# A change to a kernel

A Trainium2 kernel in raw Bass. Each change is traced through the code before it is run; then its result is given, and at the end why.

## The inputs

From the reference program:

~~~python
D_MODEL = 1024
BATCH = 1
SEQ = 256
DEPTH = 1
PLE_DIM = 256
D_FF = 2816
EPS = 1e-6
ATT_HEADS = 8
ATT_HEAD_DIM = 64
KV_LATENT = 128
IDX_HEADS = 8
IDX_HEAD_DIM = 64
TOPK_MAX = 256
Q_BLOCK = 128
ATT_SCALE = ATT_HEAD_DIM ** -0.5
IDX_W_SCALE = (IDX_HEADS ** -0.5) * (IDX_HEAD_DIM ** -0.5)
REL_BUCKETS = 32
REL_MAX_DIST = 128
HG_HEADS = 4
HG_KEY_DIM = 128
HG_VAL_DIM = 128
CHUNK = 64
ATT_WIDTH = ATT_HEADS * ATT_HEAD_DIM
IDX_Q_WIDTH = IDX_HEADS * IDX_HEAD_DIM
HG_KW = HG_HEADS * HG_KEY_DIM
HG_VW = HG_HEADS * HG_VAL_DIM
IN_SPLITS = (ATT_WIDTH, KV_LATENT, IDX_Q_WIDTH, IDX_HEAD_DIM, IDX_HEADS, HG_KW, HG_KW, HG_VW, HG_VW, D_MODEL, D_MODEL)
N_IN = sum(IN_SPLITS)
SSD_EXPAND = 2
SSD_INNER = SSD_EXPAND * D_MODEL
SSD_HEAD_DIM = 64
SSD_HEADS = SSD_INNER // SSD_HEAD_DIM
SSD_GROUPS = 4
SSD_HPG = SSD_HEADS // SSD_GROUPS
SSD_STATE = 128
SSD_CONV = 4
SSD_XBC = SSD_INNER + 2 * SSD_GROUPS * SSD_STATE
SCONV_DIM = D_MODEL
SCONV_K = 3
IN_DIM = sum(IN_SIZES)
def setup_inputs(seed=0):
    out = dict(first_inputs(seed))
    for name, value in second_inputs(seed + 1).items():
        if name != "x":
            out[name + "_2"] = value
    return out
def setup_inputs(seed=0):
    import zlib
    import numpy as np
    out = dict(_drawn_inputs(seed))
    spreads = {}
    factors = {'kv_norm_g': 3.156,
     'b_gate': 8.0,
     'ffn2_post_g': 3.496,
     'ple_pre_g': 4.611,
     'ssd_conv_b_2': 8.0,
     'd_skip_2': 3.402,
     'ssd_norm_w_2': 3.984,
     'norm_ffn_w_2': 2.725}
    for name, (base, spread) in spreads.items():
        noise = np.random.default_rng([zlib.crc32(name.encode()), seed]).standard_normal(out[name].shape)
        drawn = base * np.exp(spread * noise) if base else spread * noise
        out[name] = __import__('jax').numpy.asarray(drawn.astype(out[name].dtype))
    for name, factor in factors.items():
        out[name] = (out[name] * factor).astype(out[name].dtype)
    return out
~~~

## The kernel

This version passes the check below. Parts that the changes do not touch are left out, as marked.

~~~python
from contextlib import ExitStack
import math
import numpy as np
import concourse.bass as bass
from concourse import mybir
F32 = mybir.dt.float32
F32R = mybir.dt.float32r
U32 = mybir.dt.uint32
ALU = mybir.AluOpType
ACT = mybir.ActivationFunctionType
AX = mybir.AxisListType
P = 128
T = 256
NT = T // P
D = 1024
# ... lines 16 to 19 left out
HEADS, HEAD_DIM, LATENT = 8, 64, 128
# ... lines 21 to 34 left out
RING = 3
# ... lines 36 to 45 left out
BASE = {}
N_UNITS = 0
for _name, _n in PARTS:
    BASE[_name] = N_UNITS
# ... lines 50 to 63 left out
NREL = 384
# ... lines 65 to 67 left out
    at, out = 0, {}
# ... lines 69 to 72 left out
def in_series():
    out = {}
    def add(name, members):
        before = 0
# ... lines 77 to 79 left out
    turned = ["_n0", "_n1", "_m1", "_n2", "_n3", "_n4", "_m2", "_n5"]
# ... lines 81 to 97 left out
def build(nc, stream, small, consts, bgate, posts, xin, pin, out):
    ctx = ExitStack()
    with ctx:
        sems = {}
        series = SERIES
        def S(name):
            name = series.get(name, (name, 0))[0]
            if name not in sems:
                sems[name] = ctx.enter_context(nc.semaphore(name))
            return sems[name]
        def W(name, n):
            return S(name), n + series.get(name, (name, 0))[1]
# ... lines 110 to 117 left out
        post = sb("post", [P, D])
# ... lines 119 to 121 left out
        st = sb("st", [P, 64])
        half = sb("half", [P, 8])
        ps = ctx.enter_context(nc.psum_tensor("ps", [P, 8, 512], F32))
# ... lines 125 to 130 left out
        ident = C("ident")
# ... lines 132 to 134 left out
        def at(phase, name, shape, dt=F32, over=None):
            size = 4 * int(np.prod(shape[1:]))
            off = top.get(phase, 0) if over is None else over
            if over is None:
                top[phase] = off + size
                assert off + size <= room, (phase, name, off + size, room)
            t = nc.alloc_sbuf_tensor_at(f"{phase}_{name}", shape, dt, offset=base + off)
            return t
        def here(phase):
            return top.get(phase, 0)
        def scratch(phase):
            return at(phase, "hn", [P, NT, D])
        hn_f = scratch("f")
        sil = at("f", "sil", [P, NT, FCH])
        prod = at("f", "prod", [P, NT, FCH])
        hTh = at("f", "hTh", [P, 2, T], F32R)
        hTl = at("f", "hTl", [P, 2, T], F32R)
# ... lines 152 to 157 stand in the diff
        hn_m = scratch("m")
        qiT = at("m", "qiT", [P, PAIRS, T])
# ... lines 160 to 168 left out
        ybh = at("m", "ybh", [P, 4, T], F32R)
        ybl = at("m", "ybl", [P, 4, T], F32R)
        yah = at("m", "yah", [P, 4, T], F32R)
        yal = at("m", "yal", [P, 4, T], F32R)
        gates = at("m", "gates", [P, NT, D])
        gates_a = [vv, sgh]
# ... lines 175 to 190 left out
        lg = [nc.alloc_sbuf_tensor_at("m_lg0", [P, HEADS, P], F32, offset=base + qa_at),
              at("m", "lg1", [P, HEADS, T], over=r_at + 2 * 8192)]
        pT = at("m", "pT", [P, NT, HEADS, P], over=r_at + 3 * 8192)
        relu = [hn_m[:, 0, 0:384].rearrange("p (a b) -> p a b", a=3), hn_m[:, 0, 512:896].rearrange("p (a b) -> p a b", a=3)]
        hn_s = scratch("s")
# ... lines 196 to 215 left out
        rscr = nc.dram_tensor("rel_scratch", (HEADS, NREL), F32).ap()
# ... lines 217 to 220 left out
        def _(sp):
# ... lines 222 to 243 left out
            for t in range(NT):
                sp.wait_ge(*W("final_ready", t + 1))
                sp.dma_start(out[t * P:(t + 1) * P, :], hn_f[:, t, :]).then_inc(S("out_written"), 16)
            sp.wait_ge(*W("out_written", 16 * NT))
        @block.gpsimd
        def _(pool):
            count = [0]
            def link(ins):
                count[0] += 1
# ... lines 253 to 261 stand in the diff
                link(pool.tensor_scalar(st[:, a:b], st[:, a:b], f / width, f * EPS, ALU.mult, ALU.add))
                pool.tensor_tensor(st[:, a:b], st[:, a:b], half[:, 0:b - a], ALU.pow).then_inc(S(name), 1)
            def rstd(n, a, scale=1.0):
                for t in range(NT):
# ... lines 266 to 276 stand in the diff
            pool.tensor_tensor(st[:, 8:12], st[:, 8:12], half[:, 0:4], ALU.pow).then_inc(S("rstd_kv"), 1)
# ... lines 278 to 281 left out
            src = rscr[:, 0:T]
            src = bass.AP(tensor=src.tensor, offset=src.offset, ap=[[1, P], [NREL, HEADS], [1, T]])
            pool.dma_start(bias[:, :, :], src).then_inc(S("bias_loaded"), 16)
            for t in range(NT):
# ... lines 286 to 301 stand in the diff
            rstd("n6", 0)
        @block.tensor
        def _(pe):
            drained = {}
            def take(banks, by):
                for b in banks:
                    for name, n in drained.get(b, []):
                        pe.wait_ge(*W(name, n))
                    drained[b] = by
                return banks
            def begin(u, reg=None):
                pe.wait_ge(*W("lo_ready", u + 1))
            def three(o, a, b, start, stop, swap=False):
                (ah, al), (bh, bl) = a, b
                pe.matmul(o, ah, bh, start=start, stop=False)
                pe.matmul(o, ah, bl, start=False, stop=False)
                return pe.matmul(o, al, bh, start=False, stop=stop)
            def w(slot, a, b):
                return whi[slot][:, a:b], wlo[slot][:, a:b]
            def acts(hl, k, t=None):
                hi, lo = hl
                if t is None:
# ... lines 324 to 330 stand in the diff
                    if t and early:
                        ins.then_inc(S(early), 1)
                    if t and between:
# ... lines 334 to 339 stand in the diff
                    if n == nk - 1 and bias_row is not None:
# ... lines 341 to 350 stand in the diff
                s = u % RING
                for j in range(2):
                    for k in range(KD):
                        if ready and j == 0:
                            pe.wait_ge(*W(ready, k + 1))
                        c = k * 256 + j * P
                        ins = three(ps[:, bank, j * T:(j + 1) * T], w(s, c, c + P), acts(yT, k), k == 0, k == KD - 1)
                ins.then_inc(S("unit_used"), 1)
            def turn_pair(j, bank, ready, src, name):
                take([bank], [(f"ylo_{name}", 2 * (j + 1))])
                if ready:
                    pe.wait_ge(*W(*ready))
# ... lines 363 to 380 left out
            def turn_half(half_, banks, ready, src, name):
                turn_pair(2 * half_, banks[0], ready, src, name)
                turn_pair(2 * half_ + 1, banks[1], None, src, name)
            def ffn(f):
                u0 = BASE[f"ffn{f}"]
                name = NET_NORM[f]
                acc, gu, tr = [4, 5, 6, 7], [0, 1], 2
                TRN = S(f"tr_done{f}")
                def up(s, half_, banks, between=None):
                    for t in range(NT):
# ... lines 391 to 396 stand in the diff
                    return ins
                def turn_hidden():
                    for k in range(2):
                        for t in range(NT):
                            ins = pe.transpose(ps[:, tr, (k * NT + t) * P:(k * NT + t + 1) * P],
                                               prod[:, t, k * P:(k + 1) * P], ident)
                    ins.then_inc(TRN, 1)
                def down(s, first, between=None):
# ... lines 405 to 412 left out
                    ins.then_inc(S("unit_used"), 1)
                def last_down(s):
# ... lines 415 to 422 left out
                    ins.then_inc(S("unit_used"), 1)
# ... lines 424 to 426 left out
                def step(c, s0, first, between=None):
# ... lines 428 to 440 left out
                    down((s0 + 2) % RING, first, between)
                halves = {1: [("x_loaded0", 16), ("x_loaded1", 16)], 2: [("h_n2", 2), ("h_n2", 4)],
                          3: [("h_n5", 2), ("h_n5", 4)]}[f]
# ... lines 444 to 450 stand in the diff
                begin(u0 + 1)
                up((u0 + 1) % RING, 1, [4, 6])
                take(gu, [])
                take([tr], [])
                take(acc, [({1: "h_n1", 2: "h_n3", 3: "h_n6"}[f], {1: 2, 2: 4, 3: 2}[f])])
# ... lines 456 to 460 left out
                pe.wait_ge(*W("lo_ready", u0 + FFN_UNITS))
# ... lines 462 to 484 left out
            ins.then_inc(S("unit_used"), 1)
# ... lines 486 to 495 left out
            def level(n):
# ... lines 497 to 505 left out
                bs = take([4, 5], [("level_out", n + 1)])
# ... lines 507 to 532 left out
            banks = {("g_h", 0): ([2, 3], [("gh_out", 2)]), ("gate_b", 0): ([0, 1], [("gate_b_out", 2)]),
                     ("gate_b", 2): ([2, 3], [("gate_b_out", 4)]), ("gate_a", 0): ([6, 7], [("gate_a_out", 2)])}
            for n, (part, m) in enumerate(BETWEEN):
                level(n + 1)
                if m % 2 == 0:
                    bs = take(*banks[part, m])
# ... lines 539 to 553 left out
            def latent_queries(n):
                bs = take([4, 5], [("ql_out", 2 * (n + 1))])
# ... lines 556 to 564 left out
            bs = take([2, 3], [("gate_a_out", 4)])
# ... lines 566 to 568 left out
            for t in range(NT):
# ... lines 570 to 573 left out
                ins.then_inc(S("ybT_done"), 1)
            def logits(qt):
                nk = (qt + 1) * P
                for n in range(4):
                    b = take([4 + n], [("lg_out", 4 * qt + n + 1)])[0]
                    for r in range(2):
                        o, hd = ps[:, b, r * T:r * T + nk], 2 * n + r
                        pe.matmul(o, qlat[:, hd, qt * P:(qt + 1) * P], kvT[:, 0, 0:nk], start=True, stop=False)
                        ins = pe.matmul(o, C("flip"), bias[:, hd, T - nk:T], start=False, stop=True)
# ... lines 583 to 604 stand in the diff
                    for kt in range(qt + 1):
                        ins = pe.matmul(ps[:, b, :], ckvn[:, kt, :],
# ... lines 607 to 612 stand in the diff
                    a = HEAD_DIM * (hd % 2)
# ... lines 614 to 633 stand in the diff
                     {0: (1, [2, 3], ("ma_out", 8), hn_m, "m1")})
            ffn(2)
            u = BASE["ple_proj"]
            begin(u)
# ... lines 638 to 650 stand in the diff
            for part in ("s_c", "s_x", "s_b"):
# ... lines 652 to 654 left out
            for j in range(2):
                bs = take([2 * j, 2 * j + 1], [("gb_out", 2 * (j + 1))])
# ... lines 657 to 665 left out
            ins.then_inc(S("unit_used"), 1)
            for n in range(12):
# ... lines 668 to 676 left out
                elif n >= 4:
                    q, t = (n - 4) // 2, (n - 4) % 2
                    b = take([2 + n % 2], [("xdt_out", n - 3)])[0]
                    pe.wait_ge(*W("xs_ready", 4 * q + 4))
# ... lines 681 to 683 left out
            def sums_ahead(q):
                bs = take([4, 5], [("seg_sub", 8 * (q + 1)), ("cross_exp", 2 * (q + 1))])
# ... lines 686 to 701 left out
            def keys_by_queries(g, b):
                take([b], [("cb_out", 3 * (g + 1))])
# ... lines 704 to 714 stand in the diff
                    sums_ahead(q + 1)
# ... lines 716 to 731 left out
            bs = take([0, 1], [("ga_out", 2)])
# ... lines 733 to 751 left out
        def _(act):
            done = [0]
            count = [0]
            def link(ins):
                count[0] += 1
                ins.then_inc(S("act_chain"), 1)
                act.wait_ge(*W("act_chain", count[0]))
            def hi(u, slot):
                act.activation(whi[slot][:, :], raw[slot][:, :], ACT.Copy).then_inc(S("hi_ready"), 1)
            def through(part, n):
                act.wait_ge(*W("unit_used", BASE[part] + n))
            def ahead(n):
                while done[0] < min(n, N_UNITS):
                    u = done[0]
                    act.wait_ge(*W(f"raw_loaded{u % RING}", 16 * (u // RING + 1)))
                    if u >= RING:
                        act.wait_ge(*W("unit_used", u - RING + 1))
                    hi(u, u % RING)
                    done[0] += 1
            cur = [hn_f]
            def junk(t):
                return cur[0][:, t, :]
            def turned(n, g, banks, halves=(0, 1)):
                for f in range(4 * halves[0], 4 * halves[-1] + 4):
                    if f % 2 == 0:
                        act.wait_ge(*W(f"nT_{n}", f // 2 + 1))
                    src = ps[:, banks[f // 2], (f % 2) * T:(f % 2 + 1) * T]
                    sc = 1.0 if g is None else M(g)[:, f:f + 1]
                    act.activation(yTh[:, f, :], src, ACT.Copy, scale=sc).then_inc(S(f"yhi_{n}"), 1)
            def ffn(f):
                u0 = BASE[f"ffn{f}"]
# ... lines 783 to 819 left out
            def post_sums(part, units, n):
                for t in range(NT):
# ... lines 822 to 825 left out
                    act.activation(junk(t), ps[:, 4 + 2 * t:6 + 2 * t, :].rearrange("p a b -> p (a b)"), ACT.Square,
                                   accum_out=st[:, 2 + t:3 + t]).then_inc(S(f"ss_{n}"), 1)
# ... lines 828 to 844 left out
            act.activation(st[:, 40:48], st[:, 40:48], ACT.Exp).then_inc(S("lb_exp"), 1)
            act.activation(M("a_log"), M("a_log"), ACT.Exp).then_inc(S("alog_exp"), 1)
            def both(t):
                return t.rearrange("p a b -> p (a b)")
            def project(part, name, dst, fn, b):
                for m in range(2):
                    through(part, m + 1)
                    act.activation(both(dst[:, 2 * m:2 * m + 2, :]), ps[:, b + m, :], fn).then_inc(S(f"{name}_out"), 1)
# ... lines 853 to 857 left out
            for t in range(NT):
                through("kv", 1)
                act.activation(hn_m[:, t, 0:LATENT], ps[:, t, 0:LATENT], ACT.Square,
                               accum_out=st[:, 8 + t:9 + t]).then_inc(S("ss_kv"), 1)
                act.activation(hn_m[:, t, LATENT:LATENT + 64], ps[:, t, LATENT:LATENT + 64], ACT.Square,
                               accum_out=st[:, 10 + t:11 + t]).then_inc(S("ss_kv"), 1)
            act.wait_ge(*W("rel_done", 1))
            act.activation(rel8[:, :], ps[0:HEADS, 3, 0:NREL], ACT.Copy).then_inc(S("rel_ready"), 1)
# ... lines 866 to 869 left out
            act.activation(both(kvT[:, :, :]), ps[:, 2, :], ACT.Copy).then_inc(S("kvT_out"), 1)
# ... lines 871 to 878 left out
            for n in range(2):
                for hd in range(4 * n, 4 * n + 4):
                    act.wait_ge(*W("dots_done", hd + 1))
                    if hd >= 2:
                        act.wait_ge(*W("score_acc", 2 * (hd - 1)))
# ... lines 884 to 891 stand in the diff
                if n == 0:
                    through("i_h", 2)
                    for t in range(NT):
                        act.activation(vv[:, t, :], ps[:, t, :], ACT.Copy).then_inc(S("ih_out"), 1)
# ... lines 896 to 904 left out
            for t in range(NT):
                act.wait_ge(*W("hg_o", t + 1))
                act.activation(on[:, t, 512:1024], ps[:, t, :], ACT.Square).then_inc(S("osq_ready"), 1)
# ... lines 908 to 918 left out
            ahead(BASE["gate_a"] + 3 + RING)
            for t in range(NT):
                act.wait_ge(*W("ybT_done", t + 1))
                act.activation(ybh[:, :, t * P:(t + 1) * P], ps[:, 6 + t, :].rearrange("p (a b) -> p a b", a=4),
                               ACT.Copy, scale=M("hg_norm")).then_inc(S("ybh_ready"), 1)
# ... lines 924 to 953 stand in the diff
            turned("m1", None, (0, 1, 2, 3), (1,))
            ahead(BASE["w_out"] + 3 + RING)
            cur[0] = hn_f
            post_sums("w_out", 4, "p1")
            turned("n2", "g_ffn2", IN_NET)
            norm_sums("n2", (4, 4))
            ahead(BASE["w_out"] + 4 + RING)
            act.wait_ge(*W("p_loaded", 16))
            act.activation(pTh[:, :, :], praw[:, :, :], ACT.Copy).then_inc(S("pTh_ready"), 1)
# ... lines 963 to 970 left out
            for j in range(2):
                for t in range(NT):
# ... lines 973 to 975 left out
                    else:
                        through("ple_gate", 2 * (j + 1))
                    act.activation(pgate[:, t, j * 512:(j + 1) * 512], ps[:, 4 + 2 * t + j, :], ACT.Sigmoid,
                                   scale=st[:, t:t + 1]).then_inc(S("pg_out"), 1)
                if j == 0:
# ... lines 981 to 987 stand in the diff
            turned("n4", "g_mix2", (0, 1, 2, 3))
            ahead(BASE["ple_gate"] + 4 + RING)
            w3 = M("sconv_w")
            for n in range(4):
                through("s_c", n + 1)
                act.activation(both(cx[:, 2 * n:2 * n + 2, :]), ps[:, 4 + n, :], ACT.Copy).then_inc(S("s_c_out"), 1)
# ... lines 994 to 1016 left out
            def conv_silu(n):
                act.wait_ge(*W("conv_out", 2 * (n + 1)))
                dst = xs[:, 2 * n:2 * n + 2, :] if n < 8 else bc[:, 2 * n - 16:2 * n - 14, :]
                act.activation(both(dst), both(cvt[:, n % 2, :, :]), ACT.Silu).then_inc(S("xs_ready"), 2)
            for n in range(12):
                through("xbc", n + 1)
                if n >= 2:
                    act.wait_ge(*W("xs_ready", 2 * (n - 1)))
# ... lines 1025 to 1087 left out
        def _(dve):
            done = [0]
            count = [0]
            def link(ins):
                count[0] += 1
                ins.then_inc(S("dve_chain"), 1)
                dve.wait_ge(*W("dve_chain", count[0]))
# ... lines 1095 to 1097 left out
            def through(part, n):
                dve.wait_ge(*W("unit_used", BASE[part] + n))
            def ahead(n):
                while done[0] < min(n, N_UNITS):
                    u = done[0]
                    dve.wait_ge(*W("hi_ready", u + 1))
                    lo(u, u % RING)
                    done[0] += 1
# ... lines 1106 to 1110 left out
            def turned(n, g, banks, halves=(0, 1)):
                for f in range(4 * halves[0], 4 * halves[-1] + 4):
                    src = ps[:, banks[f // 2], (f % 2) * T:(f % 2 + 1) * T]
                    if f % 2 == 0:
                        dve.wait_ge(*W(f"yhi_{n}", f + 2))
                    if g is None:
                        ins = dve.tensor_tensor(yTl[:, f, :], src, f32(yTh[:, f, :]), ALU.subtract)
                    else:
                        ins = dve.scalar_tensor_tensor(yTl[:, f, :], src, M(g)[:, f:f + 1], f32(yTh[:, f, :]),
                                                       ALU.mult, ALU.subtract)
                    ins.then_inc(S(f"ylo_{n}"), 1)
            def ffn(f):
                u0 = BASE[f"ffn{f}"]
# ... lines 1124 to 1138 left out
                def step(c, splits):
                    hidden(c)
                    for n in range(RING):
                        if n == 1:
                            gated(2 * c)
                        if n < splits:
                            dve.wait_ge(*W("hi_ready", 3 * c + (u0 + 2 + n + 1)))
                            lo(None, (s0 + n) % RING)
                with dve.Fori(1, NCH - 1) as c:
                    step(c, RING)
# ... lines 1149 to 1169 stand in the diff
            IN_NET = (2, 3, 2, 3)
            ahead(1)
            dve.wait_ge(*W("gains_loaded", 16))
            turned("n0", "g_ffn1", IN_NET, (0,))
# ... lines 1174 to 1179 left out
            link(dve.tensor_tensor(st[:, 36:40], lbr[:, 0, :], lbr[:, 1, :], ALU.max))
            for r in range(2):
# ... lines 1182 to 1188 stand in the diff
            ahead(BASE["f_h"] + 3)
            dve.wait_ge(*W("lb_exp", 1))
            link(dve.tensor_tensor(st[:, 44:48], st[:, 40:44], st[:, 44:48], ALU.add))
            link(dve.reciprocal(st[:, 44:48], st[:, 44:48]))
            link(dve.tensor_tensor(st[:, 40:44], st[:, 40:44], st[:, 44:48], ALU.mult))
# ... lines 1194 to 1199 left out
            dve.tensor_scalar(kf[:, :, :], sg[:, :, :], -1.0, 1.0, ALU.mult, ALU.add).then_inc(S("kf_ready"), 1)
# ... lines 1201 to 1300 left out
            dve.wait_ge(*W("score_init", 3))
# ... lines 1302 to 1309 stand in the diff
                    decayed(n + 2)
# ... lines 1311 to 1318 left out
            for t in range(NT):
                dve.wait_ge(*W("osq_ready", t + 1))
                dve.tensor_reduce(st[:, 16 + 4 * t:20 + 4 * t], on[:, t, 512:1024].rearrange("p (a b) -> p a b", a=HG),
                                  AX.X, ALU.add).then_inc(S("ss_hg"), 1)
# ... lines 1323 to 1335 left out
            for t in range(NT):
                dve.wait_ge(*W("ybh_ready", t + 1))
                v = slice(t * P, (t + 1) * P)
                dve.scalar_tensor_tensor(ybl[:, :, v], ps[:, 6 + t, :].rearrange("p (a b) -> p a b", a=4),
                                         M("hg_norm"), f32(ybh[:, :, v]), ALU.mult, ALU.subtract)\
# ... lines 1341 to 1347 stand in the diff
                    dve.wait_ge(*W("lg_done", 4 * qt + n + 1))
                    src = ps[:, 4 + n, :].rearrange("p (a b) -> p a b", a=2)[:, :, 0:nk]
                    dve.tensor_tensor(lg[qt][:, 2 * n:2 * n + 2, 0:nk], src, sel, ALU.add).then_inc(S("lg_out"), 1)
# ... lines 1351 to 1399 stand in the diff
            dve.tensor_tensor(pTl[:, :, :], praw[:, :, :], f32(pTh[:, :, :]), ALU.subtract).then_inc(S("pT_split"), 1)
# ... lines 1401 to 1407 stand in the diff
            ahead(BASE["ple_gate"] + 2 + RING)
            through("ple_proj", 1)
            for j in range(2):
                for t in range(NT):
                    dve.wait_ge(*W("pg_out", 2 * j + t + 1))
# ... lines 1413 to 1422 stand in the diff
            w3 = M("sconv_w")
# ... lines 1424 to 1517 left out
            def keys_out(g):
                dve.wait_ge(*W("cb_done", g + 1))
                b = 3 if g else 6
                dve.tensor_tensor(cbm[:, g, 0, :], ps[:, b, 0:P], tri, ALU.mult).then_inc(S("cb_out"), 1)
                dve.tensor_copy(cbm[:, g, 1, :], ps[:, b, P:2 * P]).then_inc(S("cb_out"), 1)
                dve.tensor_tensor(cbm[:, g, 2, :], ps[:, b, 2 * P:3 * P], tri, ALU.mult).then_inc(S("cb_out"), 1)
# ... lines 1524 to 1528 left out
            def gated(n):
                dve.wait_ge(*W("zs_ready", n + 1))
# ... lines 1531 to 1537 stand in the diff
                    dve.wait_ge(*W("y_done", q))
# ... lines 1539 to 1544 left out
                                          ALU.subtract, ALU.min).then_inc(S("seg_sub"), 1)
# ... lines 1546 to 1551 stand in the diff
                dve.tensor_tensor(sv, sv, m, ALU.mult).then_inc(S("sc_ready"), 1)
                if q + 1 < GROUPS:
                    keys_out(q + 1)
# ... lines 1555 to 1557 left out
            gated(7)
# ... lines 1559 to 1565 stand in the diff
                for f in range(GT * g, GT * g + GT):
# ... lines 1567 to 1569 left out
            for g in range(GROUPS):
                v = xs[:, GT * g:GT * g + GT, :]
                r = ps[:, 6 + g // 2:7 + g // 2, (g % 2) * T:(g % 2 + 1) * T].to_broadcast([P, GT, T])
# ... lines 1573 to 1580 stand in the diff
                if j:
                    ahead(BASE["ssd_proj"] + 7 + RING)
                    turned("m2", None, (0, 1, 2, 3), (0,))
                for t in range(NT):
                    c = slice(j * 512, (j + 1) * 512)
# ... lines 1586 to 1608 left out
            for t in range(NT):
# ... lines 1610 to 1613 left out
                dve.tensor_tensor(h[:, t, :], h[:, t, :], acc(t), ALU.add).then_inc(S("h_n6"), 1)
            dve.wait_ge(*W("post_loaded", 80))
# ... lines 1616 to 1735 left out
~~~

## The check

Each version is built for the chip and then run in the instruction-level simulator with its race detector on. The run must end, and the outputs must be finite and agree with the reference within bounds. A version can fail by a data race, a semaphore race, a deadlock, NaN or inf, wrong values, a read of memory that it has not written, or a refusal by the build. The simulator fills memory that was never written with NaN and refuses most reads of bytes that still belong to an earlier tile.

## Change 1, to the kernel above

~~~diff
--- before.py
+++ after.py
@@ -152,6 +152,7 @@
         hTh_last = at("f", "hTh_last", [P, 2, T], F32R)
         hTl_last = at("f", "hTl_last", [P, 2, T], F32R)
         pgate = at("f", "pgate", [P, NT, D])
+        pg_squares = at("f", "pg_squares", [P, NT, D])
         praw = at("f", "praw", [P, 2, T])
         pTh = at("f", "pTh", [P, 2, T], F32R)
         pTl = at("f", "pTl", [P, 2, T], F32R)
@@ -253,9 +254,7 @@
                 ins.then_inc(S("pool_chain"), 1)
                 pool.wait_ge(*W("pool_chain", count[0]))
             link(pool.memset(half[:, :], -0.5))
-            def load_post(n, free):
-                if free is not None:
-                    pool.wait_ge(*W(free[0], free[1]))
+            def load_post(n):
                 pool.dma_start(post[:, :], posts[n:n + 1, :].to_broadcast([P, D])).then_inc(S("post_loaded"), 16)
             def root(name, a, b, width, scale=1.0):
                 f = scale ** -2
@@ -266,11 +265,11 @@
                     pool.wait_ge(*W(f"ss_{n}", t + 1))
                     root(f"rstd_{n}", a + t, a + t + 1, D, scale)
             rstd("n0", 0)
-            load_post(0, None)
+            load_post(0)
             pool.dma_start(bg[:, :], bgate).then_inc(S("bg_loaded"), 16)
             rstd("p0", 2, 0.5)
             rstd("n1", 0)
-            load_post(1, ("h_n1", 2))
+            load_post(1)
             pool.wait_ge(*W("ss_kv", 4))
             link(pool.tensor_scalar(st[:, 8:10], st[:, 8:10], 1.0 / LATENT, EPS, ALU.mult, ALU.add))
             link(pool.tensor_scalar(st[:, 10:12], st[:, 10:12], 1.0 / HEAD_DIM, EPS, ALU.mult, ALU.add))
@@ -286,16 +285,15 @@
                 pool.wait_ge(*W("ss_hg", t + 1))
                 root("rstd_hg", 16 + 4 * t, 20 + 4 * t, HGD)
             rstd("p1", 2)
-            pool.wait_ge(*W("h_n2", 4))
+            rstd("n2", 0)
+            load_post(2)
             pool.dma_start(praw[:, :, :], pin.rearrange("(k p) t -> p k t", p=P)).then_inc(S("p_loaded"), 16)
-            load_post(2, ("h_n2", 4))
-            rstd("n2", 0)
             rstd("p2", 2, 0.5)
-            load_post(3, ("h_n3", 4))
             rstd("n3", 0)
+            load_post(3)
             rstd("p3", 2)
-            load_post(4, ("h_n4", 2))
             rstd("n4", 0)
+            load_post(4)
             pool.wait_ge(*W("ss_ssd", 1))
             root("rstd_ssd", 24, 32, GT * P)
             rstd("n5", 0)
@@ -324,7 +322,7 @@
                     return hi[:, k, :], lo[:, k, :]
                 return hi[:, k, t * P:(t + 1) * P], lo[:, k, t * P:(t + 1) * P]
             yT = (yTh, yTl)
-            def row_unit(u0, n, nk, hl, banks, bias_row=None, early=None, between=None):
+            def row_unit(u0, n, nk, hl, banks, bias_row=None, early=None, between=None, ready=None):
                 begin(u0 + n)
                 s = (u0 + n) % RING
                 for t in range(NT):
@@ -334,6 +332,8 @@
                         between()
                     o = ps[:, banks[t], :]
                     for k in range(4):
+                        if ready and t == 0:
+                            pe.wait_ge(*W(ready, 4 * n + k + 1))
                         last = n == nk - 1 and k == 3
                         ins = three(o, acts(hl, 4 * n + k, t), w(s, k * 512, (k + 1) * 512),
                                     n == 0 and k == 0, last and bias_row is None)
@@ -341,10 +341,8 @@
                         ins = pe.matmul(o, ident[0:4, bias_row:bias_row + 1].to_broadcast([4, P]),
                                         bg[:, :], start=False, stop=True)
                 ins.then_inc(S("unit_used"), 1)
-            def rows(u0, nk, hl, banks, ready=None):
+            def rows(u0, nk, hl, banks):
                 for n in range(nk):
-                    if ready:
-                        pe.wait_ge(*W(ready, 4 * n + 4))
                     row_unit(u0, n, nk, hl, banks)
             def features(u, bank, ready=None):
                 begin(u)
@@ -391,6 +389,8 @@
                         if t and between:
                             between()
                         for k in range(4):
+                            if t == 0 and between:
+                                pe.wait_ge(*W(f"ylo_{name}", k + 1))
                             ins = three(ps[:, banks[t], :], acts(yT, 4 * half_ + k, t), w(s, k * 512, (k + 1) * 512),
                                         half_ == 0 and k == 0, half_ == 1 and k == 3)
                     ins.then_inc(S("unit_used"), 1)
@@ -444,7 +444,6 @@
                 if f < 3:
                     turn_half(0, [2, 3], halves[0], h, name)
                 take([4, 6], [])
-                pe.wait_ge(*W(f"ylo_{name}", 4))
                 begin(u0)
                 up(u0 % RING, 0, [4, 6], lambda: turn_half(1, [2, 3], halves[1], h, name))
                 pe.wait_ge(*W(f"ylo_{name}", KD))
@@ -583,22 +582,14 @@
                     ins.then_inc(S("lg_done"), 1)
             pe.wait_ge(*W("ql_out", 4))
             pe.wait_ge(*W("bias_loaded", 16))
-            for j in range(2):
-                logits(j)
-                if j == 0:
-                    pe.wait_ge(*W("yb_ready", 2))
-                bs = take([2 * j, 2 * j + 1], [("mb_out", 2 * (j + 1))])
-                rows(BASE["br_b"] + j, 1, (ybh, ybl), bs)
-            for qt in range(NT):
-                pe.wait_ge(*W("probs_ready", qt + 1))
-                for n in range(2 * (qt + 1)):
-                    kt, g = n // 2, n % 2
-                    m = 2 * qt + n
-                    b = take([4 + n % 2], [("pT_out", m + 1)])[0]
-                    for r in range(4):
-                        ins = pe.transpose(ps[:, b, r * P:(r + 1) * P], lg[qt][:, 4 * g + r, kt * P:(kt + 1) * P],
-                                           ident)
-                    ins.then_inc(S("pT_done"), 1)
+            def probabilities_turned(m, b):
+                qt = 0 if m < 2 else 1
+                kt, g = (m - 2 * qt) // 2, m % 2
+                take([b], [("pT_out", m + 1)])
+                for r in range(4):
+                    ins = pe.transpose(ps[:, b, r * P:(r + 1) * P], lg[qt][:, 4 * g + r, kt * P:(kt + 1) * P], ident)
+                ins.then_inc(S("pT_done"), 1)
+            def latents(qt):
                 pe.wait_ge(*W("pT_out", 2 + 4 * qt))
                 for g in range(2):
                     b = take([6 + g], [("ol_out", 2 * qt + g + 1)])[0]
@@ -607,6 +598,7 @@
                                         pT[:, kt, 4 * g:4 * g + 4, :].rearrange("p a b -> p (a b)"),
                                         start=(kt == 0), stop=(kt == qt))
                     ins.then_inc(S("ol_done"), 1)
+            def attended(qt):
                 b = take([4], [("ya_ready", qt + 1)])[0]
                 pe.wait_ge(*W("ol_out", 2 * (qt + 1)))
                 for hd in range(HEADS):
@@ -614,20 +606,45 @@
                     ins = pe.matmul(ps[a:a + 64, b, (hd // 2) * P:(hd // 2 + 1) * P],
                                     M("w_uv")[:, hd * 64:(hd + 1) * 64], olat[:, hd, :], start=True, stop=True)
                 ins.then_inc(S("oT_done"), 1)
+            def branch_a(j, t):
+                u = BASE["br_a"] + j
+                if t == 0:
+                    begin(u)
+                for k in range(4):
+                    ins = three(ps[:, 2 * j + t, :], acts((yah, yal), k, t), w(u % RING, k * 512, (k + 1) * 512),
+                                k == 0, k == 3)
+                ins.then_inc(S("unit_used") if t else S("br_a_t0"), 1)
+            logits(0)
+            pe.wait_ge(*W("yb_ready", 2))
+            rows(BASE["br_b"], 1, (ybh, ybl), take([0, 1], [("mb_out", 2)]))
+            logits(1)
+            pe.wait_ge(*W("probs_ready", 1))
+            probabilities_turned(0, 4)
+            probabilities_turned(1, 5)
+            row_unit(BASE["br_b"] + 1, 0, 1, (ybh, ybl), take([2, 3], [("mb_out", 4)]), between=lambda: latents(0))
+            attended(0)
+            take([0, 2], [("ma_out", 8)])
+            pe.wait_ge(*W("ya_ready", 1))
+            for j in range(2):
+                branch_a(j, 0)
+            pe.wait_ge(*W("probs_ready", 2))
+            for m, b in zip(range(2, 6), (4, 5, 1, 3)):
+                probabilities_turned(m, b)
+            latents(1)
+            attended(1)
+            take([1, 3], [("ma_out", 8)])
             pe.wait_ge(*W("ya_ready", 2))
             for j in range(2):
-                bs = take([2 * j, 2 * j + 1], [("ma_out", 4 * (j + 1))])
-                row_unit(BASE["br_a"] + j, 0, 1, (yah, yal), bs,
-                         between=(lambda: turn_half(0, [0, 1], ("ma_out", 4), hn_m, "m1")) if j else None)
+                branch_a(j, 1)
+            turn_half(0, [0, 1], ("ma_out", 6), hn_m, "m1")
             def out_proj(part, nk, hl, by, ready, early=None, turns={}):
                 for j in range(2):
                     for n in range(nk):
                         turn = turns.get(nk * j + n)
                         if n == 0:
                             bs = take([4 + j, 6 + j], [by[j]])
-                        if j == 0 or n == nk - 1:
-                            pe.wait_ge(*W(ready, 4 * n + 4))
                         row_unit(BASE[part] + nk * j, n, nk, hl, bs,
+                                 ready=ready if j == 0 else None,
                                  early=early if j == 1 and n == nk - 1 else None,
                                  between=(lambda: turn_half(*turn)) if turn else None)
             out_proj("w_out", 2, yT, [("h_n2", 4)] * 2, "ylo_m1", "t0_w_out",
@@ -638,13 +655,14 @@
             take([0, 1, 2, 3], [("pm_out", 4)])
             pe.wait_ge(*W("pT_split", 1))
             for t in range(NT):
+                if t:
+                    turn_half(0, [4, 6], ("h_n3", 2), h, "n3")
                 for j in range(2):
                     for k in range(2):
                         c = k * D + j * 512
                         ins = three(ps[:, 2 * t + j, :], acts((pTh, pTl), k, t), w(u % RING, c, c + 512),
                                     k == 0, k == 1)
             ins.then_inc(S("unit_used"), 1)
-            turn_half(0, [4, 6], ("h_n3", 2), h, "n3")
             out_proj("ple_gate", 2, yT, [("pg_out", 2), ("pg_out", 4)], "ylo_n3", "t0_ple_gate",
                      {0: (1, [5, 7], ("h_n3", 4), h, "n3")})
             turn_full(hn_s, "n4")
@@ -704,11 +722,12 @@
                 pe.matmul(ps[:, b, 0:T], bc[:, g, 0:P], bc[:, GROUPS + g, :], start=True, stop=True)
                 pe.matmul(ps[:, b, T:T + P], bc[:, g, P:T], bc[:, GROUPS + g, P:T],
                           start=True, stop=True).then_inc(S("cb_done"), 1)
-            pe.wait_ge(*W("xs_ready", 24))
-            keys_by_queries(0, 6)
             for q in range(8):
                 take([q % 3], [("zs_ready", q + 1)])
                 features(BASE["z"] + q, q % 3)
+                if q == 0:
+                    pe.wait_ge(*W("xs_ready", 24))
+                    keys_by_queries(0, 6)
                 if q + 1 < GROUPS:
                     keys_by_queries(q + 1, 3)
                 if q < 7:
@@ -884,8 +903,8 @@
                     act.activation(both(relu[hd % 2]), ps[:, 6 + hd % 2, 0:3 * P], ACT.Relu)\
                        .then_inc(S("relu_out"), 1)
                 if n == 0:
-                    ahead(BASE["i_h"] + n + 1 + RING)
                     exponential(2)
+            ahead(BASE["i_h"] + 1 + RING)
             for n, (part, m) in enumerate(BETWEEN):
                 if n + 3 <= len(LEVELS) + 1:
                     exponential(n + 3)
@@ -924,30 +943,42 @@
             act.wait_ge(*W("on_ready", 4))
             gate(1, "gate_a", gates_a[1], 2)
             ahead(BASE["gate_a"] + 4 + RING)
-            for qt in range(NT):
+            def exponentials(qt):
                 nk = (qt + 1) * P
                 act.wait_ge(*W("max_ready", qt + 1))
                 for hd in range(HEADS):
                     act.activation(lg[qt][:, hd, 0:nk], lg[qt][:, hd, 0:nk], ACT.Exp,
                                    bias=st[:, MAXIMA[qt] + hd:MAXIMA[qt] + hd + 1],
                                    accum_out=st[:, TOTALS[qt] + hd:TOTALS[qt] + hd + 1]).then_inc(S("exp_ready"), 1)
-                if qt == 0:
-                    ahead(BASE["br_b"] + 1 + RING)
-            for qt in range(NT):
-                for n in range(2 * (qt + 1)):
-                    kt, g = n // 2, n % 2
-                    act.wait_ge(*W("pT_done", 2 * qt + n + 1))
-                    act.activation(both(pT[:, kt, 4 * g:4 * g + 4, :]), ps[:, 4 + n % 2, :], ACT.Copy)\
-                       .then_inc(S("pT_out"), 1)
+            def probabilities_out(m, b):
+                kt, g = (m - (0 if m < 2 else 2)) // 2, m % 2
+                act.wait_ge(*W("pT_done", m + 1))
+                if m == 2:
+                    act.wait_ge(*W("ol_done", 2))
+                act.activation(both(pT[:, kt, 4 * g:4 * g + 4, :]), ps[:, b, :], ACT.Copy).then_inc(S("pT_out"), 1)
+            def latents_out(qt):
                 for g in range(2):
                     act.wait_ge(*W("ol_done", 2 * qt + g + 1))
+                    if qt:
+                        act.wait_ge(*W("oT_done", qt))
                     act.activation(both(olat[:, 4 * g:4 * g + 4, :]), ps[:, 6 + g, :], ACT.Copy)\
                        .then_inc(S("ol_out"), 1)
+            def attended_out(qt):
                 act.wait_ge(*W("oT_done", qt + 1))
                 act.activation(yah[:, :, qt * P:(qt + 1) * P], ps[:, 4, :].rearrange("p (a b) -> p a b", a=4),
                                ACT.Copy).then_inc(S("yah_ready"), 1)
-                if qt == 0:
-                    ahead(BASE["br_b"] + 2 + RING)
+            exponentials(0)
+            ahead(BASE["br_b"] + 1 + RING)
+            probabilities_out(0, 4)
+            probabilities_out(1, 5)
+            latents_out(0)
+            exponentials(1)
+            attended_out(0)
+            ahead(BASE["br_b"] + 2 + RING)
+            for m, b in zip(range(2, 6), (4, 5, 1, 3)):
+                probabilities_out(m, b)
+            latents_out(1)
+            attended_out(1)
             ahead(BASE["br_a"] + 1 + RING)
             turned("m1", None, (0, 1, 2, 3), (0,))
             ahead(BASE["br_a"] + 2 + RING)
@@ -981,7 +1012,7 @@
                     ahead(BASE["ple_gate"] + 3 + RING)
             for t in range(NT):
                 act.wait_ge(*W("pm_out", 3 + t))
-                act.activation(junk(t), pgate[:, t, :], ACT.Square, accum_out=st[:, 2 + t:3 + t])\
+                act.activation(pg_squares[:, t, :], pgate[:, t, :], ACT.Square, accum_out=st[:, 2 + t:3 + t])\
                    .then_inc(S("ss_p3"), 1)
             cur[0] = hn_s
             norm_sums("n4", (1, 2))
@@ -1149,21 +1180,29 @@
                 step(NCH - 1, min(2, N_UNITS - (u0 + FFN_UNITS - 1)))
                 done[0] = u0 + FFN_UNITS + 1
                 hidden(NCH, hTh_last, hTl_last)
-            def post_norm(n, new, src, gain_loaded, by_halves):
-                dve.wait_ge(*W("post_loaded", gain_loaded))
+            def times_gain(src, j):
+                c = slice(j * 512, (j + 1) * 512)
+                for t in range(NT):
+                    dve.tensor_tensor(scr[0][:, t, c], src(t)[:, c], post[:, c], ALU.mult).then_inc(S("dve_chain"), 1)
+                    count[0] += 1
+            def post_norm(n, new, src, by_halves, first=0):
                 def renew(t, c):
                     dve.wait_ge(*W(f"rstd_{n}", t + 1))
                     dve.scalar_tensor_tensor(h[:, t, c], scr[0][:, t, c], st[:, 2 + t:3 + t], h[:, t, c],
                                              ALU.mult, ALU.add).then_inc(S(f"h_{new}"), 1)
                 for t in range(NT):
                     dve.wait_ge(*W(f"ss_{n}", t + 1))
-                    link(dve.tensor_tensor(scr[0][:, t, :], src(t), post[:, :], ALU.mult))
-                    if not by_halves:
+                    if first < D:
+                        link(dve.tensor_tensor(scr[0][:, t, first:], src(t)[:, first:], post[:, first:], ALU.mult))
+                    else:
+                        dve.wait_ge(*W("dve_chain", count[0]))
+                    if by_halves:
+                        renew(t, slice(0, 512))
+                    else:
                         renew(t, slice(0, D))
                 if by_halves:
-                    for j in range(2):
-                        for t in range(NT):
-                            renew(t, slice(j * 512, (j + 1) * 512))
+                    for t in range(NT):
+                        renew(t, slice(512, D))
             def acc(t):
                 return ps[:, 4 + 2 * t:6 + 2 * t, :].rearrange("p a b -> p (a b)")
             scr = [hn_f]
@@ -1182,7 +1221,8 @@
                 dve.tensor_tensor(st[:, 40 + 4 * r:44 + 4 * r], lbr[:, r, :], st[:, 36:40], ALU.subtract)\
                    .then_inc(S("lb_sub"), 1)
             ahead(BASE["f_h"] + 2)
-            post_norm("p0", "n1", acc, 16, False)
+            dve.wait_ge(*W("post_loaded", 16))
+            post_norm("p0", "n1", acc, False)
             scr[0] = hn_m
             normed("n1", hn_m)
             turned("n1", "g_mix", (0, 1, 2, 3))
@@ -1302,8 +1342,7 @@
             for n in range(2):
                 for hd in range(4 * n, 4 * n + 4):
                     scores(hd)
-                if n == 0:
-                    ahead(BASE["i_h"] + n + 1 + RING)
+            ahead(BASE["i_h"] + 1 + RING)
             dve.wait_ge(*W("score_acc", 2 * HEADS))
             for n, (part, m) in enumerate(BETWEEN):
                 if n + 2 <= len(LEVELS) + 1:
@@ -1341,7 +1380,7 @@
                    .then_inc(S("yb_ready"), 1)
             best(1, 3)
             chosen(1)
-            for qt in range(NT):
+            def selected(qt):
                 nk = (qt + 1) * P
                 sel = rivals(qt).rearrange("p (a b) -> p a b", a=1).to_broadcast([P, 2, nk])
                 for n in range(HEADS // 2):
@@ -1351,49 +1390,66 @@
                 dve.wait_ge(*W("lg_out", 4 * (qt + 1)))
                 dve.tensor_reduce(st[:, MAXIMA[qt]:MAXIMA[qt] + 8], lg[qt][:, :, 0:nk], AX.X, ALU.max, negate=True)\
                    .then_inc(S("max_ready"), 1)
-                if qt == 0:
-                    ahead(BASE["gate_a"] + 4 + RING)
-                for t in range(NT):
-                    through("br_b", qt + 1)
-                    c = slice(qt * 512, (qt + 1) * 512)
-                    if qt == 0 and t == 0:
-                        dve.wait_ge(*W("gate_b_out", 4))
-                        dve.wait_ge(*W("ybT_done", 2))
-                    dve.tensor_tensor(hn_m[:, t, c], ps[:, 2 * qt + t, :], gates[:, t, c], ALU.mult)\
-                       .then_inc(S("mb_out"), 1)
+            def probabilities(qt):
+                nk = (qt + 1) * P
                 dve.wait_ge(*W("exp_ready", 8 * (qt + 1)))
                 total = st[:, TOTALS[qt]:TOTALS[qt] + 8]
                 link(dve.reciprocal(total, total))
                 r = total.rearrange("p (a b) -> p a b", b=1).to_broadcast([P, HEADS, nk])
                 dve.tensor_tensor(lg[qt][:, :, 0:nk], lg[qt][:, :, 0:nk], r, ALU.mult).then_inc(S("probs_ready"), 1)
-                if qt == 0:
-                    ahead(BASE["br_b"] + 1 + RING)
-            for qt in range(NT):
+            def branch_b_out(j):
+                through("br_b", j + 1)
+                for t in range(NT):
+                    c = slice(j * 512, (j + 1) * 512)
+                    if j == 0 and t == 0:
+                        dve.wait_ge(*W("gate_b_out", 4))
+                        dve.wait_ge(*W("ybT_done", 2))
+                    dve.tensor_tensor(hn_m[:, t, c], ps[:, 2 * j + t, :], gates[:, t, c], ALU.mult)\
+                       .then_inc(S("mb_out"), 1)
+            def attended_low(qt):
                 dve.wait_ge(*W("yah_ready", qt + 1))
                 q = slice(qt * P, (qt + 1) * P)
                 dve.tensor_tensor(yal[:, :, q], ps[:, 4, :].rearrange("p (a b) -> p a b", a=4), f32(yah[:, :, q]),
                                   ALU.subtract).then_inc(S("ya_ready"), 1)
-                if qt == 0:
-                    ahead(BASE["br_b"] + 2 + RING)
+            def branch_a_out(j, t, n):
+                if t == 0:
+                    dve.wait_ge(*W("br_a_t0", j + 1))
+                else:
+                    through("br_a", j + 1)
+                dve.wait_ge(*W("gate_a_out", 4))
+                c = slice(j * 512, (j + 1) * 512)
+                dve.tensor_tensor(gates_a[j][:, t, :], ps[:, 2 * j + t, :], gates_a[j][:, t, :], ALU.mult)\
+                   .then_inc(S("ma_out"), 1)
+                dve.wait_ge(*W("ma_out", 2 * n + 1))
+                dve.tensor_tensor(hn_m[:, t, c], hn_m[:, t, c], gates_a[j][:, t, :], ALU.add)\
+                   .then_inc(S("ma_out"), 1)
+            selected(0)
+            ahead(BASE["gate_a"] + 4 + RING)
+            probabilities(0)
+            branch_b_out(0)
+            selected(1)
+            ahead(BASE["br_b"] + 1 + RING)
+            branch_b_out(1)
+            attended_low(0)
+            probabilities(1)
+            ahead(BASE["br_b"] + 2 + RING)
+            branch_a_out(0, 0, 0)
+            branch_a_out(1, 0, 1)
+            attended_low(1)
+            branch_a_out(0, 1, 2)
+            turned("m1", None, (0, 1, 2, 3), (0,))
+            branch_a_out(1, 1, 3)
             ahead(BASE["br_a"] + 1 + RING)
-            for j in range(2):
-                if j:
-                    turned("m1", None, (0, 1, 2, 3), (0,))
-                for t in range(NT):
-                    through("br_a", j + 1)
-                    dve.wait_ge(*W("gate_a_out", 4))
-                    c = slice(j * 512, (j + 1) * 512)
-                    n = 2 * (2 * j + t)
-                    dve.tensor_tensor(gates_a[j][:, t, :], ps[:, 2 * j + t, :], gates_a[j][:, t, :], ALU.mult)\
-                       .then_inc(S("ma_out"), 1)
-                    dve.wait_ge(*W("ma_out", n + 1))
-                    dve.tensor_tensor(hn_m[:, t, c], hn_m[:, t, c], gates_a[j][:, t, :], ALU.add)\
-                       .then_inc(S("ma_out"), 1)
-                ahead(BASE["br_a"] + j + 1 + RING)
+            ahead(BASE["br_a"] + 2 + RING)
             turned("m1", None, (0, 1, 2, 3), (1,))
+            ahead(BASE["w_out"] + 2 + RING)
+            scr[0] = hn_f
+            dve.wait_ge(*W("post_loaded", 32))
+            dve.wait_ge(*W("nT_m1", 4))
+            through("w_out", 2)
+            times_gain(acc, 0)
             ahead(BASE["w_out"] + 3 + RING)
-            scr[0] = hn_f
-            post_norm("p1", "n2", acc, 32, True)
+            post_norm("p1", "n2", acc, True, 512)
             turned("n2", "g_ffn2", IN_NET)
             ahead(BASE["w_out"] + 4 + RING)
             dve.wait_ge(*W("pTh_ready", 1))
@@ -1401,7 +1457,8 @@
             dve.wait_ge(*W("rstd_n2", NT))
             ffn(2)
             ahead(BASE["ple_proj"] + 2)
-            post_norm("p2", "n3", acc, 48, True)
+            dve.wait_ge(*W("post_loaded", 48))
+            post_norm("p2", "n3", acc, True)
             turned("n3", "g_ple", (4, 6, 5, 7), (0,))
             ahead(BASE["ple_proj"] + 3)
             turned("n3", "g_ple", (4, 6, 5, 7), (1,))
@@ -1413,10 +1470,14 @@
                     c = slice(j * 512, (j + 1) * 512)
                     dve.tensor_tensor(pgate[:, t, c], pgate[:, t, c], ps[:, 2 * t + j, :], ALU.mult)\
                        .then_inc(S("pm_out"), 1)
+                    dve.wait_ge(*W("post_loaded", 64))
+                    dve.wait_ge(*W("ss_n3", NT))
+                    dve.wait_ge(*W("pm_out", 2 * j + t + 1))
+                    link(dve.tensor_tensor(hn_s[:, t, c], pgate[:, t, c], post[:, c], ALU.mult))
                 if j == 0:
                     ahead(BASE["ple_gate"] + 3 + RING)
-            dve.wait_ge(*W("pm_out", 4))
-            post_norm("p3", "n4", lambda t: pgate[:, t, :], 64, False)
+            scr[0] = hn_s
+            post_norm("p3", "n4", None, False, D)
             normed("n4", hn_s)
             turned("n4", "g_mix2", (0, 1, 2, 3))
             ahead(BASE["ple_gate"] + 4 + RING)
@@ -1531,7 +1592,6 @@
                 dve.wait_ge(*W("y_out", 2 * n + 2))
                 v = xs[:, 2 * n:2 * n + 2, :]
                 dve.tensor_tensor(v, v, zs[:, :, :], ALU.mult).then_inc(S("z_out"), 1)
-            keys_out(0)
             for q in range(8):
                 dve.wait_ge(*W("bc_done", q + 1))
                 if q:
@@ -1546,6 +1606,8 @@
                 if q:
                     y_out(dve, S, xs, ps, ds, q - 1)
                     gated(q - 1)
+                else:
+                    keys_out(0)
                 dve.wait_ge(*W("seg_exp", 2 * (q + 1)))
                 m = cbm[:, q // 2:q // 2 + 1, :, :].rearrange("p a b c -> p a (b c)").to_broadcast([P, 4, 3 * P])
                 sv = seg[:, :, :, :].rearrange("p a b c -> p a (b c)")
@@ -1559,7 +1621,7 @@
             ahead(BASE["z"] + 8 + RING)
             dve.wait_ge(*W("ssg_done", GROUPS))
             dve.tensor_copy(st[:, 24:32], ps[:, 3, 0:8]).then_inc(S("ss_ssd"), 1)
-            ahead(BASE["g_a"] + 2 + RING)
+            ahead(BASE["g_a"] + 1 + RING)
             dve.wait_ge(*W("rb_done", 1))
             nw = M("ssd_norm")
             def low_halves(g):
@@ -1573,8 +1635,7 @@
                 dve.tensor_tensor(v, v, r, ALU.mult).then_inc(S("yn_out"), 1)
                 if g:
                     low_halves(g - 1)
-                if g == 2:
-                    ahead(BASE["g_a"] + 3 + RING)
+                    ahead(BASE["g_a"] + g + 1 + RING)
             low_halves(GROUPS - 1)
             ahead(BASE["ssd_proj"] + 4 + RING)
             for j in range(2):
~~~

### Trace

1. Hunks, in order.
   - SBUF: new `pg_squares` in phase f.
   - Pool: `load_post` loses its free-waits and is reordered after the `rstd` calls.
   - PE `row_unit`: gains a per-k `ready` wait. `rows` loses its wait. `up` gets per-k `ylo` waits.
   - PE branches: the block over `logits`, `br_b`, transposes, latents and `br_a` is rebuilt. It touches banks 0-7 and semaphores `pT_out`, `ol_out`, `ya_ready`, `br_a_t0`, `ma_out`. The m1 turn threshold changes from `ma_out` 4 to 6.
   - PE later parts: the n3 turn moves inside `ple_proj`, and keys 0 moves after `features`.
   - ACT: matching functions for exponentials, probabilities, latents and attended; p3 squares go to `pg_squares`.
   - DVE: `times_gain`, a new `post_norm`, matching branch order, p3 products into `hn_s`, moved `keys_out(0)` and `ahead` calls.

2. Pool. Is `post` overwritten while read? `load_post(1)` follows `rstd("n1", 0)`, which waits `ss_n1` 2. Those sums are taken from the renewed `h`, and the `h` updates depend on products that read `post`. The `norm_sums` body is left out, so that link is not printed. Counts stay 16, 32, 48, 64, 80, matching the DVE waits.

3. PE, start of the branches. `logits(0)` uses banks 4-7 with `lg_out` 1-4. `rows(BASE["br_b"], ...)` takes banks 0,1, so `drained` is `("mb_out", 2)`. `logits(1)` sets banks 4-7 to `lg_out` 5-8. `probabilities_turned(0, 4)` and `(1, 5)` wait `lg_out` 5 and 6, which DVE gives in `selected(1)`. DVE reaches that after `probabilities(0)` and `branch_b_out(0)`. The latter needs `br_b` unit 1, issued before `logits(1)`, so this part moves.

4. `br_b` unit 2 goes to banks 2,3 (`mb_out` 4) with `latents(0)` between. That waits `pT_out` 2, from ACT's `probabilities_out(0, 4)` and `(1, 5)`. Banks 6,7 wait `lg_out` 7,8. `attended(0)` waits `ol_out` 2, which `latents_out(0)` gives. ACT then does `exponentials(1)` on `max_ready` 2, then `attended_out(0)`. DVE reaches `attended_low(0)` after `branch_b_out(1)`. No cycle.

5. First half of branch a. `take([0, 2], [("ma_out", 8)])` waits `mb_out` 2 and 4, then records `drained[0] = drained[2] = [("ma_out", 8)]`. `branch_a(0, 0)` writes bank 0 and `branch_a(1, 0)` writes bank 2, each incrementing `br_a_t0`. DVE's `branch_a_out(0, 0, 0)` and `(1, 0, 1)` bring `ma_out` to 2 and 4.

6. Turns m = 2..5 use banks 4, 5, 1, 3, waiting `ya_ready` 1, `pT_out` 2, `mb_out` 2 and `mb_out` 4. All are reachable: `attended_low(0)` and `branch_b_out(1)` come before `probabilities(1)` on DVE. For m=2, ACT waits `ol_done` 2 before overwriting `pT` kt 0, which protects the latents of qt 0. `latents(1)` waits `pT_out` 6. `attended(1)` takes bank 4 after `pT_out` 3, leading to `ya_ready` 2.

7. Second half. `take([1, 3], [("ma_out", 8)])` waits `pT_out` 5 and 6, then banks 1 and 3 are written and `unit_used` incremented twice. PE next runs `turn_half(0, [0, 1], ("ma_out", 6), hn_m, "m1")`. Does the 6 govern this turn? `turn_half` calls `turn_pair(2 * half_, banks[0], ...)`, whose first line is `take([bank], ...)` with bank 0. `take` runs `for name, n in drained.get(b, [])` and then `pe.wait_ge(*W(name, n))`. The last take of bank 0 was in step 5, because steps 6 and 7 take only 4, 5, 1, 3, 6, 7. So PE waits `ma_out` 8 before it ever uses the 6.

8. Who brings `ma_out` from 6 to 8? Each `branch_a_out` adds 2, so `branch_a_out(0, 1, 2)` ends at 6. The next DVE statement is `turned("m1", None, (0, 1, 2, 3), (0,))`, and only after it comes `branch_a_out(1, 1, 3)`. In `turned`, f=0 waits `yhi_m1` 2. ACT gives that in its own `turned("m1", ...)`, which first waits `nT_m1` 1. `nT_m1` has to come from the PE transposes of this pair, behind the bank 0 take. The increment itself is in left-out lines, but those transposes are what the wait names.
   The cycle is PE on `ma_out` 8, DVE on `yhi_m1` 2, ACT on `nT_m1` 1. The series offset in `W` shifts threshold and count alike, so it does not help. In the version before, bank 0 was recorded with `ma_out` 4, met by j=0 before DVE's `turned`.

9. Remaining places. `times_gain(acc, 0)` writes `hn_f[:, t, 0:512]` after `w_out` unit 2. ACT's `post_sums("w_out", 4, "p1")` writes squares to `junk(t)`, which is the same `hn_f[:, t, :]`. ACT has no visible wait on DVE's products, and the `lo_ready` values PE needs come from `ahead(BASE["w_out"] + 2 + RING)`, issued before them. That is a second fault: an unordered overwrite of the product that `post_norm` later reads. It lies behind the stall of step 8.

10. p3: squares go to `pg_squares` and products to `hn_s`, so that pair is kept apart. `keys_by_queries(0, 6)` and `keys_out(0)` move together within q=0, and bank 3 for group 1 is separate from bank 6. Whether `seg_exp` work needs `cb` earlier is in left-out lines.

11. Weighing. The three-engine wait of step 8 depends on no timing: `ma_out` stops at 6 on every schedule. It comes before the `hn_f` overwrite, which is never reached. The forecast is a hang around the m1 turn, with the `hn_f` data race ranked second.

Verdict before the run: it deadlocks (chance of passing: 2 in 100).

### Result

The version deadlocked.

~~~text
DeadlockException: Deadlock detected!
simulate(): machine quiescent with 21 timeline(s) still parked — deadlock:
  core 0 I-1850: parked on SemWait { wait: SyncWait { sync_type: semaphore, id: 173, ant_name: Some("ma_out"), wait_mode: sem_ge_imm, wait_value: Some(8), wait_reg: None }, receive_overhead_ns: 12 }
  core 0 I-218: parked on SemWait { wait: SyncWait { sync_type: semaphore, id: 113, ant_name: Some("sss"), wait_mode: sem_ge_imm, wait_value: Some(7), wait_reg: None }, receive_overhead_ns: 35 }
  core 0 I-5909: parked on SemWait { wait: SyncWait { sync_type: semaphore, id: 129, ant_name: Some("nTs"), wait_mode: sem_ge_imm, wait_value: Some(9), wait_reg: None }, receive_overhead_ns: 8 }
[cut]
~~~

## Trying a fix

Step 8: I-1850, parked on `ma_out` 8, fits bank 0's `take`. Bank 1's record repeats the slip. Record 4 for banks 0 and 2, 6 for bank 1, 8 for bank 3. Step 9's overwrite also needs separate squares, and banks 4 and 6 separate reads.

~~~diff
--- before.py
+++ after.py
@@ -624,5 +624,5 @@
             row_unit(BASE["br_b"] + 1, 0, 1, (ybh, ybl), take([2, 3], [("mb_out", 4)]), between=lambda: latents(0))
             attended(0)
-            take([0, 2], [("ma_out", 8)])
+            take([0, 2], [("ma_out", 4)])
             pe.wait_ge(*W("ya_ready", 1))
             for j in range(2):
@@ -633,5 +633,6 @@
             latents(1)
             attended(1)
-            take([1, 3], [("ma_out", 8)])
+            take([1], [("ma_out", 6)])
+            take([3], [("ma_out", 8)])
             pe.wait_ge(*W("ya_ready", 2))
             for j in range(2):
@@ -985,6 +986,8 @@
             turned("m1", None, (0, 1, 2, 3), (1,))
             ahead(BASE["w_out"] + 3 + RING)
+            cur[0] = pg_squares
+            act.wait_ge(*W("lo_ready", BASE["w_out"] + 3 + RING))
+            post_sums("w_out", 4, "p1")
             cur[0] = hn_f
-            post_sums("w_out", 4, "p1")
             turned("n2", "g_ffn2", IN_NET)
             norm_sums("n2", (4, 4))
~~~

At `ma_out` 6, banks 0 and 1 and the first half of `hn_m` are ready, so the turn starts before `branch_a_out(1, 1, 3)`. The p1 squares no longer overwrite the products. The new ACT wait is met by `ahead(BASE["w_out"] + 3 + RING)` on DVE, which needs only ACT work issued earlier. Risks are an address overlap between `pg_squares` and a left-out phase m tile, and a later fault hidden by the stall; passing is likelier than not. Chance of passing: 72 in 100.

The patched version failed with a data race.

~~~text
RaceCondition: Single-core race (core 0)
READ(s_cbm_98) without proper synchronization with prior op WRITE(s_cbm_98) which is DVE instruction #585, but this READ is only synchronized with DVE instructions through #584.
Prior Instruction I-7618 : DVE TensorTensor wait:S[cb_done]>=1 out=[dt.float32@s_cbm_98_set:[[1536, 128], [1, 128]]] in=[dt.float32@ps_set+3072:[[4096, 128], [1, 128]], dt.float32@cn_set+128:[[2304, 128], [1, 128]]] op=AluOpType.mult  update:S[cb_out]++1
Current Instruction I-7622 : DVE TensorTensor wait:S[seg_exp]>=2 out=[dt.float32@s_seg_103_set:[[1536, 128], [1, 1536]]] in=[dt.float32@s_seg_103_set:[[1536, 128], [1, 1536]], dt.float32@s_cbm_98_set:[[1536, 128], [0, 4], [1, 384]]] op=AluOpType.mult  update:S[sc_ready]++1
~~~

### A second try, on top of the first

The first fault is gone: the run is past the m1 turn, and a fault it hid now shows. I-7618 is the first product of `keys_out(0)`, reading bank 6 and writing `cbm`. I-7622 is the `sv` times `m` product of q=0, which reads `cbm`; it waits only `seg_exp` 2, and is ordered only through instruction #584, one short of #585. The change moved `keys_out(0)` from before the q loop into q=0, right in front of that `seg_exp` wait. Queue order on DVE does not cover a read after a write. Group 0 gives three `cb_out` increments, so the repair has to wait `cb_out` 3 behind the moved call. Later groups are written two or more steps before their use, behind the waits of `gated`.

~~~diff
--- before.py
+++ after.py
@@ -1612,4 +1612,5 @@
                 else:
                     keys_out(0)
+                    dve.wait_ge(*W("cb_out", 3))
                 dve.wait_ge(*W("seg_exp", 2 * (q + 1)))
                 m = cbm[:, q // 2:q // 2 + 1, :, :].rearrange("p a b c -> p a (b c)").to_broadcast([P, 4, 3 * P])
~~~

The wait counts exactly the three writes of `keys_out(0)`, so both products, the copy and the later read of `cbm` are ordered. All three are issued before it on DVE and need only `cb_done` 1, so it cannot deadlock, and later `cb_out` increments come behind the wait. What remains is a still later fault, most likely around the moved `ahead` calls of g_a, whose ACT partner is in left-out lines; that risk is modest. Chance of passing: 85 in 100.

The patched version passed the check.

The runs confirm the `ma_out` cycle and the missing `cb_out` wait. The patched version passed the check and was not run on a chip. Both faults are cured; moved squares and the `lo_ready` wait were not tested alone. That wait rests on the left-out body of `lo`, and it puts all the p1 squares behind DVE's first-half products and the split that follows them. "which needs only ACT work issued earlier" is false: `times_gain` first needs `post_loaded` 32, `nT_m1` 4 and two `w_out` units.

## Why change 1 failed

The rule comes from the code: `take` waits for the recorded drain before any threshold stated at the call. In the kernel before the change, bank 0 was recorded with `ma_out` 4, met before DVE's `turned`. These are real semaphore waits, so a chip would hang too (not run).

The second fault has its own rule. A read on the same engine needs a wait or an explicit drain that covers the write; the Trainium skill's page "VectorE: DVE Perf Modes" says that the automatic drain between two Vector instructions does not make a read after a write safe. Before the change `keys_out(0)` stood ahead of the `seg_sub` work, so `seg_exp`, which likely follows that work on ACT, covered the writes to `cbm` as well. Moved behind `seg_sub`, they are no longer covered by that same wait.

The trace in hindsight. Steps 7 and 8 decided it: drain 8 on bank 0 against a count that stops at 6. The first message confirms that wait.

Step 10 is false: "Whether `seg_exp` work needs `cb` earlier is in left-out lines". The printed `m = cbm[...]` is read by the printed multiply, and the order of the printed `seg_sub` and `keys_out(0)` lines shows the gap. The second message confirms it, and the patched version waits for `cb_out` 3.

Step 9's second fault was never run: the first try already moved the squares to `pg_squares`, and the lines between `post_sums` and its activation are left out. Step 2 leaned on the unseen `norm_sums`, step 8 on the unseen `nT_m1` increment.

To carry over. When a bank's recorded drain is merged across banks and a consumer is moved behind a later stage, compare the drain count with what the draining engine has issued before it waits for that stage, and not only with the explicit threshold at the call. When a write is moved on its own engine, check again which wait covers its reader.
